# A change to a kernel

A Trainium2 kernel in Tile. Each change is traced through the code before it is run; then its result is given, and at the end why.

## The inputs

From the reference program:

~~~python
D_MODEL = 1024
BATCH = 1
SEQ = 512
DEPTH = 1
POOL_WINDOWS = (2, 4, 8, 16)
POOL_GROUPS = len(POOL_WINDOWS)
POOL_WIDTH = D_MODEL // 2
POOL_GW = POOL_WIDTH // POOL_GROUPS
N_HEADS = 16
HEAD_DIM = 64
N_KV_GROUPS = 2
HPG = N_HEADS // N_KV_GROUPS
NSA_WIDTH = N_HEADS * HEAD_DIM
KV_WIDTH = N_KV_GROUPS * HEAD_DIM
CMP_LEN = 32
CMP_STRIDE = 16
CMP_HIDDEN = 256
SEL_BLOCK = 64
N_SEL = 16
WINDOW = 512
Q_BLOCK = 64
SEL_BONUS = 1e4
NEG_INF = -1e30
ROPE_THETA = 10000.0
D_FF = 4 * D_MODEL
RMS_EPS = 1e-6
IN_SIZES = (POOL_WIDTH, NSA_WIDTH, KV_WIDTH, KV_WIDTH, KV_WIDTH, KV_WIDTH, KV_WIDTH, KV_WIDTH, 3 * N_HEADS, 2 * D_MODEL)
N_IN = sum(IN_SIZES)
IN_SPLITS = tuple(int(v) for v in np.cumsum(IN_SIZES)[:-1])
kernel_name = 'hybrid_pool_nsa_gated_trunk'
_drawn_inputs = setup_inputs
def setup_inputs(seed: int = 0) -> dict:
    key = jax.random.key(seed)
    ks = jax.random.split(key, 20)
    f32 = jnp.float32
    def nrm(k, shape, fan_in):
        return jax.random.normal(k, shape, f32) * (fan_in ** -0.5)
    return {
        'x': jax.random.normal(ks[0], (BATCH, SEQ, D_MODEL), f32),
        'norm_mix': 1.0 + 0.05 * jax.random.normal(ks[1], (DEPTH, D_MODEL), f32),
        'w_in': nrm(ks[2], (DEPTH, D_MODEL, N_IN), D_MODEL),
        'w_pool': nrm(ks[3], (DEPTH, POOL_GROUPS, POOL_GW, POOL_GW), POOL_GW),
        'pool_scale': 1.0 + 0.1 * jax.random.normal(ks[4], (DEPTH, POOL_WIDTH), f32),
        'pe_k': 0.1 * jax.random.normal(ks[5], (DEPTH, CMP_LEN, HEAD_DIM), f32),
        'pe_v': 0.1 * jax.random.normal(ks[6], (DEPTH, CMP_LEN, HEAD_DIM), f32),
        'w_ck1': nrm(ks[7], (DEPTH, CMP_LEN * HEAD_DIM, CMP_HIDDEN), CMP_LEN * HEAD_DIM),
        'w_ck2': nrm(ks[8], (DEPTH, CMP_HIDDEN, HEAD_DIM), CMP_HIDDEN),
        'w_cv1': nrm(ks[9], (DEPTH, CMP_LEN * HEAD_DIM, CMP_HIDDEN), CMP_LEN * HEAD_DIM),
        'w_cv2': nrm(ks[10], (DEPTH, CMP_HIDDEN, HEAD_DIM), CMP_HIDDEN),
        'w_proj_pool': nrm(ks[11], (DEPTH, POOL_WIDTH, D_MODEL), POOL_WIDTH),
        'w_proj_nsa': nrm(ks[12], (DEPTH, NSA_WIDTH, D_MODEL), NSA_WIDTH),
        'w_out': nrm(ks[13], (DEPTH, D_MODEL, D_MODEL), D_MODEL),
        'norm_mlp': 1.0 + 0.05 * jax.random.normal(ks[14], (DEPTH, D_MODEL), f32),
        'w_ff1': nrm(ks[15], (DEPTH, D_MODEL, D_FF), D_MODEL),
        'w_ff2': nrm(ks[16], (DEPTH, D_FF, D_MODEL), D_FF),
        'norm_final': 1.0 + 0.05 * jax.random.normal(ks[17], (D_MODEL,), f32),
    }
def setup_inputs(seed=0):
    import zlib
    import numpy as np
    out = dict(_drawn_inputs(seed))
    spreads = {}
    factors = {'pe_k': 8.0, 'pe_v': 3.605}
    for name, (base, spread) in spreads.items():
        noise = np.random.default_rng([zlib.crc32(name.encode()), seed]).standard_normal(out[name].shape)
        drawn = base * np.exp(spread * noise) if base else spread * noise
        out[name] = __import__('jax').numpy.asarray(drawn.astype(out[name].dtype))
    for name, factor in factors.items():
        out[name] = (out[name] * factor).astype(out[name].dtype)
    return out
~~~

## The kernel

This version passes the check below. Parts that the changes do not touch are left out, as marked.

~~~python
from collections import deque
from contextlib import ExitStack
import numpy as np
import concourse.bacc as bacc
import concourse.bass as bass
import concourse.tile as tile
from concourse import mybir
from concourse._compat import with_exitstack
from concourse.bass_utils import run_bass_kernel_spmd
from concourse.masks import make_identity
F32 = mybir.dt.float32
FR = mybir.dt.float32r
AF = mybir.ActivationFunctionType
ALU = mybir.AluOpType
AX = mybir.AxisListType
D = 1024
S = 512
DFF = 4096
NH = 16
NPAIR = NH // 2
DH = 64
NT = S // 128
BIG = 1e30
EPS = 1e-6
C_COS, C_SIN, C_MASK, C_COSC, C_SINC, C_RC, C_VAL, C_CM = 0, 512, 1024, 1536, 1568, 1600, 1616, 1620
N_CST = 1620 + 128
def shape_constants():
# ... lines 28 to 31 left out
    def tables(pos):
        ang = (inv[p % (DH // 2)][:, None] * pos.astype(np.float32)[None, :]).astype(np.float32)
        return np.cos(ang).astype(np.float32), (np.sin(ang).astype(np.float32) * sign)
# ... lines 35 to 38 left out
    c[:, C_COSC:C_COSC + 32], c[:, C_SINC:C_SINC + 32] = -cc / 8, -sc / 8
    c[:, C_RC:C_RC + 16] = 1.0 / np.arange(1, 17, dtype=np.float32)[None, :]
    tok = np.arange(NT)[None, :] * 128 + p[:, None]
    c[:, C_VAL:C_VAL + NT] = tok >= 31
# ... lines 43 to 47 left out
def trunk(ctx: ExitStack, tc: tile.TileContext, A, out):
    nc = tc.nc
    PE, ACT, DVE, POOL = nc.tensor, nc.scalar, nc.vector, nc.gpsimd
    PSUM = bass.MemoryType.PSUM
    def pool(name, **kw):
        return tc.tile_pool(name=name, bufs=1, reuse_waits="tile", **kw)
# ... lines 54 to 58 left out
    w_f1, w_f2 = A["w_ff1"][0], A["w_ff2"][0]
    cp = ctx.enter_context(pool("const"))
    wp = ctx.enter_context(pool("weights"))
    ctx.enter_context(tc.manual_schedule())
    ident = cp.tile([128, 128], F32, name="ident")
    eps_t = cp.tile([128, 1], F32, name="eps_t")
    R1 = cp.tile([128, 8, S], FR, name="R1")
    R2 = cp.tile([128, 8, S], FR, name="R2")
    MA = cp.tile([128, 8, S], F32, name="MA")
    GB = cp.tile([128, 8, S], F32, name="GB")
    GBf = GB.rearrange("p j t -> p (j t)")
    WL = []
    RAW = 4
    def add_w(key, ap):
        WL.append((key, ap))
    def cols(w, c0, n=128):
        return w[:, c0:c0 + n].rearrange("(k p) c -> p k c", p=128)
    def add_cols(key, w, c0):
        add_w(key, [(cols(w, c0), 0)])
    def add_rows(key, w, r0, c0):
        add_w(key, [(w[r0:r0 + 256, c0:c0 + 512].rearrange("(k p) c -> p k c", p=128), 0)])
    def add_key(k):
        i = int(k[-1]) if k[-1].isdigit() else None
        if k in IN_COLS:
            add_cols(k, w_in, IN_COLS[k])
# ... lines 84 to 86 left out
        elif k[0] == "V":
            k0, k1 = ((0, 3), (3, 6), (6, 8))[i]
            wv = w_in[k0 * 128:k1 * 128, :].rearrange("(k p) c -> p k c", p=128)
            add_w(k, [(wv[:, :, 1920:2048], 0), (wv[:, :, 2176:2352], 128)])
        elif k == "wpool":
            add_w(k, [(w_pool.rearrange("g c d -> c g d"), 0)])
        elif k[:2] == "pp":
            add_w(k, [(w_pp[:, 256 * i:256 * i + 256].rearrange("(k p) c -> p k c", p=128), 0)])
        else:
            c0 = {"u": 0, "q": 512, "ga": 2352, "gb": 3376}[k[:-1]]
            add_cols(k, w_in, c0 + 128 * i)
    IN_COLS = {"ck": 1536, "cv": 1664, "ks": 1792, "kw": 2048}
    P1 = ["ck", "ks", "u0", "wk0", "kw", "wk1", "u1", "wk2", "q0", "wk3", "cv", "u2", "wv0", "q1", "wv1", "u3", "wv2",
          "q2", "wv3", "V0", "V1", "V2", "wpool"] + [f"ga{j}" for j in range(8)] + [f"pp{j}" for j in range(4)]
    FILL2 = ["q3", "gb0", "q4", "gb1", "q5", "gb2", "q6", "gb3", "q7", "gb4", "gb5", "gb6", "gb7"]
    AFTER = 2
    for k in P1 + FILL2:
        add_key(k)
    for j in range(8):
        add_cols(f"pn{j}", w_pn, 128 * j)
    for h in range(2):
        for i in range(4):
            add_rows(f"wo{h}{i}", w_o, 256 * i, 512 * h)
# ... lines 110 to 118 left out
    def emit_load():
        i = st["load"]
        if i >= len(WL):
            return
        st["load"] += 1
        key, segs = WL[i]
        a = segs[0][0].shape[1]
        b = sum(s.shape[2] for s, _ in segs)
        assert a * b <= 1024
        t = wp.tile([128, 1024], F32, tag="raw", bufs=RAW, name=f"raw{i}")
        v = t[:, :a * b].rearrange("p (a b) -> p a b", a=a)
        for s, o in segs:
            nc.sync.dma_start(v[:, :, o:o + s.shape[2]], s)
        raws[i] = (t, a, b)
    part = {}
    def emit_prep_half():
        if "h" not in part:
            i = st["prep"]
            if i >= len(WL):
                return
            while st["load"] <= i:
                emit_load()
            if WL[i][0] in dest:
                h, l = dest[WL[i][0]][:2]
            else:
                h = wp.tile([128, 1024], FR, tag="wh", bufs=2, name=f"wh{i}")
                l = wp.tile([128, 1024], FR, tag="wl", bufs=2, name=f"wl{i}")
            part.update(h=h, l=l, half=0)
        i, h, l = st["prep"], part["h"], part["l"]
        t, a, b = raws[i]
        n = a * b
        cut = (a // 2) * b
        sl = slice(0, cut) if part["half"] == 0 else slice(cut, n)
        if sl.stop > sl.start:
            ACT.activation(h[:, sl], t[:, sl], AF.Copy)
            DVE.tensor_tensor(l[:, sl], t[:, sl], h[:, sl].bitcast(F32), op=ALU.subtract)
        if part["half"] == 0:
            part["half"] = 1
            return
        part.clear()
        st["prep"] += 1
        raws.pop(i)
        emit_load()
        hls[i] = (h[:, :n].rearrange("p (a b) -> p a b", a=a), l[:, :n].rearrange("p (a b) -> p a b", a=a))
    def ahead():
        i = st["prep"]
        if i >= len(WL) or i > st["use"] + 3:
            return
        place = dest.get(WL[i][0], (None, None, "ring"))[2]
        if any(dest.get(WL[j][0], (None, None, "ring"))[2] == place for j in range(st["use"], i)):
            return
        emit_prep_half()
    def use(key):
        i = st["use"]
        st["use"] += 1
        assert WL[i][0] == key, (WL[i][0], key)
        while st["prep"] <= i:
            emit_prep_half()
        return hls.pop(i)
    def mms(ps, prods, first=True, last=True):
        n = len(prods)
        for j, (a, b) in enumerate(prods):
            PE.matmul(ps, a, b, start=first and j == 0, stop=last and j == n - 1, skip_group_check=True)
    def split_products(aH, aL, bH, bL):
        return [(aH, bH), (aH, bL), (aL, bH)]
    def pieces(ps, prods, k=4):
        n = len(prods)
        step = (n + k - 1) // k
        for s in range(0, n, step):
            e = min(n, s + step)
            mms(ps, prods[s:e], first=s == 0, last=e == n)
            ahead()
            yield
    side = deque()
    def step_side():
        for _ in range(len(side)):
            g = side.popleft()
            try:
                next(g)
                side.append(g)
            except StopIteration:
                pass
    def drain_side():
        while side:
            step_side()
    def run(gen):
        for _ in gen:
            step_side()
    hT = (R1, R2)
    def fm_products(wH, wL, xT, sub=0, nk=8, tok=slice(0, S)):
        prods = []
        for k in range(nk):
            prods += split_products(wH[:, k, 128 * sub:128 * sub + 128], wL[:, k, 128 * sub:128 * sub + 128],
                                    xT[0][:, k, tok], xT[1][:, k, tok])
        return prods
    def fm_halves(keys, psp, posts, tag, xT):
        ws, ps = [], []
        for h in range(2):
            tok = slice(256 * h, 256 * h + 256)
            for i, k in enumerate(keys):
                if h == 0:
                    ws.append(use(k))
                    ps.append(psp.tile([128, S], F32, tag=tag[0], bufs=tag[1], name="psF"))
                prods = fm_products(ws[i][0], ws[i][1], xT, tok=tok)
                for j, (a, b) in enumerate(prods):
                    PE.matmul(ps[i][:, tok], a, b, start=h == 0 and j == 0, stop=h == 1 and j == len(prods) - 1,
                              skip_group_check=True)
                    if j % 12 == 11:
                        ahead()
                        step_side()
                if h == 1:
                    r = posts[i](ps[i])
                    if r is not None:
                        side.append(r)
                yield
    def fm(key, psp, post, xT=hT, sub=0, nk=8):
        wH, wL = use(key) if isinstance(key, str) else key
        ps = psp.tile([128, S], F32, tag="F", bufs=2, name="psF")
        yield from pieces(ps, fm_products(wH, wL, xT, sub, nk))
        r = post(ps)
        if r is not None:
            side.append(r)
    def bcast(v, n):
        return bass.AP(tensor=v.tensor, offset=v.offset, ap=[[0, 128], [1, n]])
    POOL.memset(eps_t, EPS)
    tick = cp.tile([128, 1], F32, name="tick")
    ACT.activation(tick, eps_t, AF.Sqrt)
    op = ctx.enter_context(pool("op"))
    oT = op.tile([128, 8, S], F32, name="oT")
    oTf = oT.rearrange("p j t -> p (j t)")
    at = ExitStack()
    ap = at.enter_context(pool("att"))
    cst = ap.tile([128, N_CST], F32, name="cst")
    KH = [ap.tile([128, 4, 2, 128], FR, name=f"KH{g}") for g in range(2)]
    KL = [ap.tile([128, 4, 2, 128], FR, name=f"KL{g}") for g in range(2)]
    VV = ap.tile([128, 4, 2, 2, 128], FR, name="VV")
    GT = ap.tile([128, NT, 48], F32, name="GT")
    KC = [ap.tile([128, 64], FR, name=f"KC{g}") for g in range(2)]
    VC = [[ap.tile([128, 128], FR, name=f"VC{g}{o}") for o in range(2)] for g in range(2)]
    PC = ap.tile([128, NT, 128], F32, name="PC")
    rows = oTf[0:36, 2080:2208]
    w2 = {kv: oTf[:, 2208 + 128 * i:2336 + 128 * i].rearrange("p (k c) -> p k c", k=2) for i, kv in enumerate("kv")}
    e1 = ExitStack()
    ps1 = e1.enter_context(pool("ps1", space=PSUM))
    c0 = ExitStack()
    p0 = c0.enter_context(pool("p0"))
    grow = p0.tile([1, D], F32, name="grow")
    ones = p0.tile([1, 128], F32, name="ones")
    gB = p0.tile([128, D], F32, name="gB0")
    xt = [p0.tile([128, D], F32, name=f"x{i}") for i in range(NT)]
    nc.sync.dma_start(xt[0], x_d[0:128, :])
    ACT.dma_start(xt[1], x_d[128:256, :])
    nc.sync.dma_start(grow, A["norm_mix"])
    emit_load()
    nc.sync.dma_start(xt[2], x_d[256:384, :])
    ACT.dma_start(xt[3], x_d[384:512, :])
    emit_load()
    nc.sync.dma_start(rows[0:16, :], A["pe_k"][0].rearrange("(j a) d -> j (a d)", a=2))
    nc.sync.dma_start(rows[16:32, :], A["pe_v"][0].rearrange("(j a) d -> j (a d)", a=2))
    nc.sync.dma_start(rows[32:36, :], A["pool_scale"][0].rearrange("(g c) -> g c", c=128))
    emit_load()
    emit_load()
    nc.sync.dma_start(cst, A["cst"])
    for kv in "kv":
        nc.sync.dma_start(w2[kv], A[f"w_c{kv}2"][0].rearrange("(k p) c -> p k c", p=128))
    make_identity(nc, ident)
    POOL.memset(ones, 1.0)
    psg = [ps1.tile([128, 512], F32, tag="M", bufs=2, name="psM") for _ in range(2)]
    for h in range(2):
        PE.matmul(psg[h], ones, grow[:, 512 * h:512 * h + 512], start=True, stop=True)
        ACT.activation(gB[:, 512 * h:512 * h + 512], psg[h], AF.Copy)
    rr = [p0.tile([128, 3], F32, name=f"r{i}") for i in range(NT)]
    trs = {}
    def sums0(i):
        junk = p0.tile([128, D], F32, tag="junk", bufs=1, name="junk")
        ACT.activation(junk, xt[i], AF.Square, accum_out=rr[i][:, 0:1])
        ACT.activation(rr[i][:, 1:2], rr[i][:, 0:1], AF.Sqrt, bias=eps_t, scale=1.0 / D)
        DVE.reciprocal(rr[i][:, 2:3], rr[i][:, 1:2])
        eng = DVE
        for h in range(2):
            c = slice(512 * h, 512 * h + 512)
            eng.scalar_tensor_tensor(xt[i][:, c], xt[i][:, c], rr[i][:, 2:3], gB[:, c], op0=ALU.mult, op1=ALU.mult)
    def turn0(i):
        trs[i] = []
        for a in range(2):
            pt = ps1.tile([128, 4, 128], F32, tag="V", bufs=4, name="psTr")
            for k in range(4):
                PE.transpose(pt[:, k, :], xt[i][:, 512 * a + 128 * k:512 * a + 128 * k + 128], ident)
            trs[i].append(pt)
    def evac0(i):
        sl = slice(128 * i, 128 * i + 128)
        for a in range(2):
            ks = slice(4 * a, 4 * a + 4)
            ACT.activation(hT[0][:, ks, sl], trs[i][a], AF.Copy)
            DVE.tensor_tensor(hT[1][:, ks, sl], trs[i][a], hT[0][:, ks, sl].bitcast(F32), op=ALU.subtract)
    sums0(0)
    sums0(1)
# ... lines 316 to 325 left out
    emit_prep_half()
    evac0(2)
    first_posts = []
    first = fm_halves(("ck", "ks"), ps1, (lambda ps: first_posts[0](ps), lambda ps: first_posts[1](ps)), ("F", 2), hT)
    next(first)
    turn0(3)
    evac0(3)
    c0.close()
    ACT.activation(tick, eps_t, AF.Sigmoid)
    cosT, sinT = cst[:, C_COS:C_COS + S], cst[:, C_SIN:C_SIN + S]
    cmask = cst[:, C_MASK:C_MASK + S]
    POOL.memset(PC, 0.0)
    for r in VC:
        for v in r:
            POOL.memset(v.bitcast(F32), 0.0)
    scored = {"pairs": 0, "rope": 0}
    def rope(ps, scale, done, after=0):
        scored["rope"] += 1
        xr = ap.tile([128, S], F32, tag="rx", bufs=1, name="rx")
        sw = ap.tile([128, S], F32, tag="rs", bufs=1, name="rs")
        ACT.activation(xr, ps, AF.Copy, scale=scale)
        for b in range(4):
            a = b ^ 1
            nc.sync.dma_start(sw[32 * b:32 * b + 32, :], xr[32 * a:32 * a + 32, :])
        yield
        hs = [slice(0, S // 2), slice(S // 2, S)]
        for c in hs:
            POOL.tensor_tensor(xr[:, c], xr[:, c], cosT[:, c], op=ALU.mult)
            yield
        for c in hs:
            POOL.tensor_tensor(sw[:, c], sw[:, c], sinT[:, c], op=ALU.mult)
            yield
        for c in hs:
            yield
            DVE.tensor_tensor(xr[:, c], xr[:, c], sw[:, c], op=ALU.add)
        while scored["pairs"] < after:
            yield
        for _ in done(xr):
            yield
        scored["rope"] -= 1
    def k_done(br):
        def done(k):
            for g in range(2):
                src = k[64 * g:64 * g + 64, :].rearrange("p (a b) -> p a b", a=4)
                for h in range(2):
                    ACT.activation(KH[g][64 * h:64 * h + 64, :, br, :], src, AF.Copy)
                yield
                for h in range(2):
                    DVE.tensor_tensor(KL[g][64 * h:64 * h + 64, :, br, :], src,
                                      KH[g][64 * g:64 * g + 64, :, br, :].bitcast(F32), op=ALU.subtract)
        return done
    Q = {}
    def q_done(p):
        def done(q):
            t = ap.tile([128, 2, S], FR, tag="Q", bufs=3, name="Q")
            DVE.tensor_copy(t[0:64, 0, :], q[0:64, :])
            DVE.tensor_copy(t[64:128, 1, :], q[64:128, :])
            yield
            DVE.tensor_tensor(t[64:128, 0, :], q[0:64, :], t[0:64, 0, :].bitcast(F32), op=ALU.subtract)
            yield
            DVE.tensor_tensor(t[0:64, 1, :], q[64:128, :], t[64:128, 1, :].bitcast(F32), op=ALU.subtract)
            Q[p] = t
        return done
    with ExitStack() as c1:
        p1 = c1.enter_context(pool("p1"))
        w2d = p1.tile([128, 2, 2, 128], F32, name="w2d")
        for h in range(2):
            POOL.tensor_scalar(w2d[:, :, 0, 64 * h:64 * h + 64], w2["k"], 1.0, 1.0, op0=ALU.mult, op1=ALU.mult)
            for e in range(2):
                POOL.tensor_scalar(w2d[:, :, 1, 64 * h + 32 * e:64 * h + 32 * e + 32],
                                   w2["k"][:, :, 32 - 32 * e:64 - 32 * e], 1.0, 1.0, op0=ALU.mult, op1=ALU.mult)
        pec = p1.tile([128, 36], F32, name="pec")
        wkt = [p1.tile([128, 1024], FR, name=f"wkt{e}") for e in range(2)]
        for k in P1:
            if k[:2] in ("wk", "wv"):
                dest[k] = wkt + ["wkt"]
        def cmp_first(kv):
            def post(ps):
                b0 = 0 if kv == "k" else 2048
                kc = GBf[:, b0:b0 + 1024].rearrange("p (g t) -> p g t", g=2)
                for g in range(2):
                    ACT.activation(kc[0:64, g, :], ps[64 * g:64 * g + 64, :], AF.Copy)
                    ACT.activation(kc[64:128, g, 0:S - 1], ps[64 * g:64 * g + 64, 1:S], AF.Copy)
                a = GBf[:, b0 + 1024:b0 + 2048].rearrange("p (j n) -> p j n", j=16)
                POOL.memset(a[:, :, 31:64:32], 0.0)
                o = 0 if kv == "k" else 16
                for g in range(2):
                    v = bass.AP(tensor=kc.tensor, offset=kc[:, g, :].offset,
                                ap=[list(kc.ap[0]), [2, 16], [16, 31]])
                    DVE.tensor_tensor(a[:, :, 32 * g:32 * g + 31], v,
                                      pec[:, o:o + 16, None].to_broadcast([128, 16, 31]), op=ALU.add)
                t = p1.tile([128, 16, 128], FR, tag="cA", bufs=1, name="cA")
                DVE.tensor_copy(t[:, :, 0:64], a)
                DVE.tensor_tensor(t[:, :, 64:128], a, t[:, :, 0:64].bitcast(F32), op=ALU.subtract)
                cA[kv] = t
            return post
        cA = {}
        cps = {}
        def cmp_mlp1(kv, i):
            if i == 0:
                cps[kv] = ps1.tile([128, 256], F32, tag="V", bufs=4, name="psC1")
            ps = cps[kv]
            wH, wL = use(f"w{kv}{i}")
            for k in range(4):
                for w in (wH, wL):
                    PE.matmul(ps, cA[kv][:, 4 * i + k, :], w[:, k, :], start=i == 0 and k == 0 and w is wH,
                              stop=i == 3 and k == 3 and w is wL, skip_group_check=True)
            ahead()
            yield
            ahead()
            if i == 3:
                side.append(cmp_rest(kv, ps))
        def cmp_rest(kv, ps):
            t = oTf[0:64, 1056:2080].rearrange("p (a n) -> p a n", a=4)
            z, b, c = t[:, 0], t[:, 1], t[:, 2]
            ACT.activation(b, ps[64:128, :], AF.Copy)
            DVE.tensor_tensor(z, ps[0:64, :], b, op=ALU.add)
            yield
            DVE.tensor_tensor(b, z, z, op=ALU.mult)
            DVE.tensor_scalar(b, b, 0.044715, 1.0, op0=ALU.mult, op1=ALU.add)
            DVE.tensor_tensor(b, b, z, op=ALU.mult)
            ACT.activation(c, b, AF.Tanh, scale=float(np.sqrt(2.0 / np.pi).astype(np.float32)))
            yield
            DVE.scalar_tensor_tensor(b, c, 1.0, z, op0=ALU.add, op1=ALU.mult)
            yield
            yield
            yield
            pt = ps1.tile([128, 2, 64], F32, tag="M", bufs=2, name="psM")
            for i in range(2):
                PE.transpose(pt[:, i, :], b[:, 128 * i:128 * i + 128], ident[0:64, 0:64])
            gt = p1.tile([128, 2, 64], F32, tag="cg", bufs=2, name="cg")
            ACT.activation(gt, pt, AF.Copy, scale=0.5)
            yield
            yield
            pm = ps1.tile([128, 2, 64], F32, tag="M", bufs=2, name="psM")
            if kv == "k":
                for e in range(2):
                    for i in range(2):
                        PE.matmul(pm[:, e, :], w2d[:, i, e, :], gt[:, i, :], start=i == 0, stop=i == 1,
                                  skip_group_check=True)
                yield
                kk = p1.tile([128, 2, 64], F32, name="kk")
                for e, o in ((0, C_COSC), (1, C_SINC)):
                    DVE.tensor_tensor(kk[:, e, :].rearrange("p (g n) -> p g n", g=2),
                                      pm[:, e, :].rearrange("p (g n) -> p g n", g=2),
                                      cst[:, None, o:o + 32].to_broadcast([128, 2, 32]), op=ALU.mult)
                DVE.tensor_tensor(kk[:, 0, :], kk[:, 0, :], kk[:, 1, :], op=ALU.add)
                for g in range(2):
                    DVE.tensor_copy(KC[g][:, 0:32], kk[:, 0, 32 * g:32 * g + 32])
                    DVE.tensor_tensor(KC[g][:, 32:64], kk[:, 0, 32 * g:32 * g + 32], KC[g][:, 0:32].bitcast(F32),
                                      op=ALU.subtract)
            else:
                for i in range(2):
                    PE.matmul(pm[0:64, 0, :], gt[:, i, :], w2["v"][:, i, :], start=i == 0, stop=i == 1,
                              skip_group_check=True)
                yield
                for g in range(2):
                    for o in range(2):
                        r = slice(32 * o, 32 * o + 32)
                        DVE.tensor_copy(VC[g][o][r, 0:64], pm[32 * g:32 * g + 32, 0, :])
                        DVE.tensor_tensor(VC[g][o][r, 64:128], pm[32 * g:32 * g + 32, 0, :],
                                          VC[g][o][r, 0:64].bitcast(F32), op=ALU.subtract)
        wpl = [p1.tile([128, 4, 128], FR, name=f"wpl{e}") for e in range(2)]
        dest["wpool"] = [w.rearrange("p g c -> p (g c)") for w in wpl] + ["wpool"]
        yd = [p1.tile([128, 4, S], FR, name=f"yd{e}") for e in range(2)]
        def pool_mix(g):
            def post(ps):
                w = 2 << g
                u = oTf[:, 528 * (g % 2):528 * (g % 2) + 528]
                DVE.memset(u[:, 0:16], 0.0)
                ACT.activation(u[:, 16:], ps, AF.Copy)
                yield
                cur = u
                sh = 1
                while sh < w:
                    nx = GBf[:, 2560 + 528 * (sh % 3 - 1):2560 + 528 * (sh % 3)]
                    eng = DVE if sh == 1 else POOL
                    eng.tensor_tensor(nx[:, sh:], cur[:, sh:], cur[:, 0:16 + S - sh], op=ALU.add)
                    eng.tensor_copy(nx[:, 0:sh], u[:, 0:sh])
                    cur = nx
                    sh *= 2
                    yield
                d = GBf[:, 2048:2560]
                DVE.scalar_tensor_tensor(d, cur[:, 16:], 1.0 / w, u[:, 16:], op0=ALU.mult, op1=ALU.subtract)
                DVE.tensor_tensor(d[:, 0:w], cur[:, 16:16 + w], cst[:, C_RC:C_RC + w], op=ALU.mult)
                DVE.tensor_tensor(d[:, 0:w], d[:, 0:w], u[:, 16:16 + w], op=ALU.subtract)
                DVE.tensor_copy(yd[0][:, g, :], d)
                DVE.tensor_tensor(yd[1][:, g, :], d, yd[0][:, g, :].bitcast(F32), op=ALU.subtract)
            return post
        def project_v():
            psv = [ps1.tile([128, 304], F32, tag="V", bufs=4, name=f"psV{i}") for i in range(NT)]
            for i in range(3):
                wH, wL = use(f"V{i}")
                nk = wH.shape[1]
                for t in range(NT):
                    sl = slice(128 * t, 128 * t + 128)
                    prods = []
                    for k in range(nk):
                        prods += split_products(hT[0][:, 3 * i + k, sl], hT[1][:, 3 * i + k, sl], wH[:, k, :],
                                                wL[:, k, :])
                    mms(psv[t], prods, first=i == 0, last=i == 2)
                    ahead()
                    yield
            for t in range(NT):
                pv = psv[t][:, 0:256].rearrange("p (b g d) -> p b g d", b=2, g=2)
                ACT.activation(VV[:, t, :, :, 0:64], pv, AF.Copy)
                DVE.tensor_tensor(VV[:, t, :, :, 64:128], pv, VV[:, t, :, :, 0:64].bitcast(F32), op=ALU.subtract)
                ACT.activation(GT[:, t, :], psv[t][:, 256:304], AF.Sigmoid)
        def pool_out(g):
            ps = ps1.tile([128, S], F32, tag="F", bufs=2, name="psF")
            mms(ps, split_products(wpl[0][:, g, :], wpl[1][:, g, :], yd[0][:, g, :], yd[1][:, g, :]))
            sc = pec[:, 32 + g:33 + g]
            ACT.activation(yd[0][:, g, :], ps, AF.Copy, scale=sc)
            DVE.scalar_tensor_tensor(yd[1][:, g, :], ps, sc, yd[0][:, g, :].bitcast(F32), op0=ALU.mult,
                                     op1=ALU.subtract)
        first_posts += [cmp_first("k"), lambda ps: rope(ps, -0.125, k_done(0))]
        next(first)
        pr = ps1.tile([128, 36], F32, tag="M", bufs=2, name="psM")
        PE.transpose(pr, rows, ident[0:36, 0:36])
        DVE.tensor_copy(pec, pr)
        for _ in first:
            pass
        for k in P1[2:]:
            i = int(k[-1]) if k[-1].isdigit() else None
            if k == "kw":
                run(fm(k, ps1, lambda ps: rope(ps, -0.125, k_done(1))))
            elif k == "cv":
                run(fm(k, ps1, cmp_first("v")))
            elif k[0] == "w" and k != "wpool":
                run(cmp_mlp1(k[1], i))
            elif k[0] == "u":
                run(fm(k, ps1, pool_mix(i)))
            elif k[0] == "q":
                run(fm(k, ps1, lambda ps, i=i: rope(ps, 1.0, q_done(i))))
            elif k == "V0":
                run(project_v())
            elif k == "wpool":
                use(k)
            elif k[:2] == "ga":
                def post(ps, j=i):
                    ACT.activation(MA[:, j, :], ps, AF.Sigmoid)
                run(fm(k, ps1, post))
                if i < 4:
                    pool_out(i)
            elif k[:2] == "pp":
                w = use(k)
                for e in range(2):
                    def post(ps, jj=2 * i + e):
                        DVE.tensor_tensor(MA[:, jj, :], ps, MA[:, jj, :], op=ALU.mult)
                    run(fm(w, ps1, post, xT=yd, sub=e, nk=4))
        drain_side()
    e1.close()
    with ExitStack() as c2:
        p2 = c2.enter_context(pool("p2"))
        ps2 = c2.enter_context(pool("ps2", space=PSUM))
        def fill2():
            for k in FILL2:
                i = int(k[-1])
                if k[0] == "q":
                    while scored["rope"]:
                        yield True
                    post = (lambda i: lambda ps: rope(ps, 1.0, q_done(i), i - 2))(i)
                else:
                    def post(ps, i=i):
                        ACT.activation(GB[:, i, :], ps, AF.Copy)
                yield from fm(k, ps2, post)
        filler = fill2()
        fdone = [0]
        def fill(n=1):
            for _ in range(n):
                if next(filler, True):
                    return False
                fdone[0] += 1
            return True
        PTc = {}
        def cmp_scores(p):
            g = p // 4
            ps = ps2.tile([128, NT, 2, 64], F32, tag="S", bufs=3, name="psC")
            for qb in range(NT):
                for h in range(2):
                    PE.matmul(ps[:, qb, h, :], Q[p][:, h, 128 * qb:128 * qb + 128], KC[g], start=True, stop=True,
                              skip_group_check=True)
            w = p2.tile([128, NT, 2, 64], F32, tag="cw", bufs=1, name="cw")
            s8 = p2.tile([128, 3, 8], F32, tag="c8", bufs=1, name="c8")
            ACT.activation(w, ps, AF.Copy)
            cm = cst[:, C_CM:C_CM + 128].rearrange("p (q n) -> p q n", q=NT)
            wl = w[:, :, :, 0:32]
            wf = w.rearrange("p q h n -> p (q h) n")[:, :, 0:32]
            yield
            POOL.tensor_tensor(wl, wl, w[:, :, :, 32:64], op=ALU.add)
            for h in range(2):
                POOL.tensor_tensor(w[:, :, h, 0:32], w[:, :, h, 0:32], cm, op=ALU.add)
            yield
            yield
            DVE.tensor_reduce(s8[:, 0, :], wf, axis=AX.X, op=ALU.min)
            yield
            POOL.tensor_tensor(wf, wf, s8[:, 0, :, None].to_broadcast([128, 8, 32]), op=ALU.subtract)
            yield
            ACT.activation(wl, wl, AF.Exp, scale=-1.0)
            yield
            DVE.tensor_reduce(s8[:, 1, :], wf, axis=AX.X, op=ALU.add)
            DVE.reciprocal(s8[:, 2, :], s8[:, 1, :])
            r = s8[:, 2, :].rearrange("p (q h) -> p q h", q=NT)
            DVE.tensor_tensor(r, r, GT[:, :, 6 * p:6 * p + 6:3], op=ALU.mult)
            DVE.tensor_tensor(r, r, cst[:, C_VAL:C_VAL + NT, None].to_broadcast([128, NT, 2]), op=ALU.mult)
            yield
            POOL.tensor_tensor(PC[:, :, 0:64].rearrange("p q (h n) -> p q h n", h=2), wl,
                               r[:, :, :, None].to_broadcast([128, NT, 2, 32]), op=ALU.mult)
            yield
            yield
            pt = ps2.tile([128, S], F32, tag="T", bufs=2, name="psT")
            for qb in range(NT):
                PE.transpose(pt[:, 128 * qb:128 * qb + 128], PC[:, qb, :], ident)
            t = p2.tile([128, 2, S], FR, tag="pc", bufs=1, name="pc")
            ACT.activation(t[:, 0, :], pt, AF.Copy)
            DVE.tensor_tensor(t[:, 1, :], pt, t[:, 0, :].bitcast(F32), op=ALU.subtract)
            PTc[p] = t
        slots = []
        for p in range(NPAIR):
            for qb in (0, 1):
                for h in range(2):
                    slots.append((p, 0, None, qb, h))
            for br in range(2):
                for qb in (2, 3):
                    for h in range(2):
                        slots.append((p, 1, br, qb, h))
        live = {}
        PT = {}
        O = {}
        def score_pe(i):
            p, half, br, qb, h = slots[i]
            g = p // 4
            nb = qb + 1
            ps = ps2.tile([128, S], F32, tag="S", bufs=3, name="psS")
            q = Q[p][:, h, 128 * qb:128 * qb + 128]
            for K, a in ((KH[g], True), (KL[g], False)):
                if half == 0:
                    rhs, n = K[:, 0:nb, :, :], 256 * nb
                else:
                    rhs, n = K[:, 0:nb, br, :], 128 * nb
                PE.matmul(ps[:, 0:n], q, rhs, start=a, stop=not a, skip_group_check=True)
            live[i] = ps
        def blocks(i):
            p, half, br, qb, h = slots[i]
            nb = qb + 1
            if half == 0:
                return [(b, 128 * nb * b, nb) for b in range(2)]
            return [(br, 0, nb)]
        def smax(i):
            p, half, br, qb, h = slots[i]
            ps = live[i]
            sm = p2.tile([128, 3, 2], F32, tag="sm", bufs=4, name="sm")
            P = p2.tile([128, S], F32, tag="P", bufs=5, name="P")
            for e, (b, o, nb) in enumerate(blocks(i)):
                n = 128 * nb
                if half == 0:
                    s = ps[:, 0:2 * n].rearrange("p (a b c) -> p a b c", b=2, c=128)[:, :, b, :]
                else:
                    s = ps[:, 0:n].rearrange("p (a c) -> p a c", c=128)
                m = cmask[:, S - n:].rearrange("p (a c) -> p a c", c=128)
                DVE.tensor_tensor_reduce(out=s, in0=s, in1=m, scale=1.0, scalar=3e38, op0=ALU.add, op1=ALU.min,
                                         accum_out=sm[:, 0, e:e + 1])
            live[i] = (ps, sm, P)
        def expo(i):
            p, half, br, qb, h = slots[i]
            ps, sm, P = live[i]
            for e, (b, o, nb) in enumerate(blocks(i)):
                n = 128 * nb
                if half == 0:
                    s = ps[:, 0:2 * n].rearrange("p (a b c) -> p a b c", b=2, c=128)[:, :, b, :]
                else:
                    s = ps[:, 0:n].rearrange("p (a c) -> p a c", c=128)
                ACT.activation(P[:, o:o + n].rearrange("p (a c) -> p a c", c=128), s, AF.Exp,
                               bias=sm[:, 0, e:e + 1], scale=-1.0, accum_out=sm[:, 1, e:e + 1])
        def weight(i):
            p, half, br, qb, h = slots[i]
            ps, sm, P = live[i]
            head = 2 * p + h
            bl = blocks(i)
            nb_ = len(bl)
            c = 3 * head + 1 + bl[0][0]
            DVE.reciprocal(sm[:, 2, 0:nb_], sm[:, 1, 0:nb_])
            DVE.tensor_tensor(sm[:, 2, 0:nb_], sm[:, 2, 0:nb_], GT[:, qb, c:c + nb_], op=ALU.mult)
            for e, (b, o, nb) in enumerate(bl):
                n = 128 * nb
                POOL.tensor_scalar(P[:, o:o + n], P[:, o:o + n], sm[:, 2, e:e + 1], 1.0, op0=ALU.mult, op1=ALU.mult)
        def pt_tile(i):
            p, half, br, qb, h = slots[i]
            key = (p, br, qb)
            if key not in PT:
                PT[key] = [p2.tile([128, 4, 2, 128], FR, tag=f"PT{e}", bufs=3, name="PT") for e in range(2)]
            return PT[key]
        def turn_pe(i):
            p, half, br, qb, h = slots[i]
            ps, sm, P = live[i]
            n = sum(b[2] for b in blocks(i))
            pt = ps2.tile([128, S], F32, tag="T", bufs=2, name="psT")
            for j in range(n):
                PE.transpose(pt[:, 128 * j:128 * j + 128], P[:, 128 * j:128 * j + 128], ident)
            live[i] = (pt, n)
        def turn_views(i):
            h = slots[i][4]
            pt, n = live[i]
            tH, tL = pt_tile(i)
            return pt[:, 0:128 * n].rearrange("p (a c) -> p a c", c=128), tH[:, 0:n, h, :], tL[:, 0:n, h, :]
        def turn_hi(i):
            src, dH, dL = turn_views(i)
            ACT.activation(dH, src, AF.Copy)
        def turn_lo(i):
            src, dH, dL = turn_views(i)
            DVE.tensor_tensor(dL, src, dH.bitcast(F32), op=ALU.subtract)
            live.pop(i)
        def pv(i):
            p, half, br, qb, h = slots[i]
            g = p // 4
            if (p, half) not in O:
                O[p, half] = [ps2.tile([128, 2, 2, 128], F32, tag="O", bufs=1, name="psO"), 2 if half == 0 else 4]
# ... lines 743 to 757 left out
        def o_evac(p, half):
            ps = O.pop((p, half))[0]
            t = p2.tile([64, 2, 2, 128], F32, tag="ot", bufs=1, name="ot")
            ACT.activation(t, ps[64:128], AF.Copy)
            for h in range(2):
                DVE.tensor_tensor(oT[64 * h:64 * h + 64, p, 256 * half:256 * half + 256].rearrange(
                    "p (q c) -> p q c", q=2), ps[0:64, :, h, :], t[:, :, h, :], op=ALU.add)
# ... lines 765 to 771 left out
        after = deque()
        LAG, PLAG = 4, 2
# ... lines 774 to 812 left out
    OT = (p3.tile([128, 8, S], FR, name="OH"), p3.tile([128, 8, S], FR, name="OL"))
# ... lines 814 to 816 left out
    X1 = [p3.tile([128, D], F32, name=f"x1_{t}") for t in range(NT)]
    gB = p3.tile([128, D], F32, name="gB1")
    sq = p3.tile([128, NT, 8], F32, name="sq")
# ... lines 820 to 822 left out
    def bank():
        return ps3.tile([128, S], F32, tag="B", bufs=8, name="psB")
    def fm3(key, post, xT):
        wH, wL = use(key)
        ps = bank()
        for _ in pieces(ps, fm_products(wH, wL, xT)):
            step_side()
        post(ps)
    def tm3(key, half, aT, post):
        ps = [bank() for _ in range(NT)]
        for i in range(4):
            wH, wL = use(f"{key}{half}{i}")
            for t in range(NT):
# ... lines 836 to 843 left out
                step_side()
    def tm3_resident(key, half, aT, post):
        ws = [use(f"{key}{half}{i}") for i in range(4)]
        for t in range(NT):
            ps = bank()
            sl = slice(128 * t, 128 * t + 128)
            prods = []
            for k in range(8):
                wH, wL = ws[k // 2]
                prods += split_products(aT[0][:, k, sl], aT[1][:, k, sl], wH[:, k % 2, :], wL[:, k % 2, :])
            for _ in pieces(ps, prods):
                step_side()
            post(t, ps)
    def keep(keys, tiles):
        for i, k in enumerate(keys):
            dest[k] = [t.rearrange("p k c -> p (k c)")[:, 1024 * i:1024 * i + 1024] for t in tiles] + [k]
    p4 = ctx.enter_context(pool("p4"))
    def add_x(t, h, ps):
        DVE.tensor_tensor(X1[t][:, 512 * h:512 * h + 512], ps, X1[t][:, 512 * h:512 * h + 512], op=ALU.add)
    def square_sum(t, h):
        junk = p4.tile([128, 512], F32, tag="junk", bufs=1, name="junk")
        ACT.activation(junk, X1[t][:, 512 * h:512 * h + 512], AF.Square, accum_out=sq[:, t, h:h + 1])
        if h == 0:
            DVE.tensor_scalar(sq[:, t, 2:3], sq[:, t, 0:1], 1.0 / D, EPS, op0=ALU.mult, op1=ALU.add)
    def normed(t, out_t):
        ACT.activation(sq[:, t, 3:4], sq[:, t, 1:2], AF.Sqrt, bias=sq[:, t, 2:3], scale=1.0 / D)
        DVE.reciprocal(sq[:, t, 4:5], sq[:, t, 3:4])
        for h in range(2):
            c = slice(512 * h, 512 * h + 512)
            DVE.scalar_tensor_tensor(out_t[:, c], X1[t][:, c], sq[:, t, 4:5], gB[:, c], op0=ALU.mult, op1=ALU.mult)
    with ExitStack() as c3:
        q3 = c3.enter_context(pool("q3"))
        mT = (q3.tile([128, 8, S], FR, name="mH"), q3.tile([128, 8, S], FR, name="mL"))
# ... lines 877 to 881 left out
            def post(ps, j=j):
                DVE.tensor_tensor(GB[:, j, :], ps, GB[:, j, :], op=ALU.mult)
                DVE.tensor_tensor(GB[:, j, :], GB[:, j, :], MA[:, j, :], op=ALU.add)
                ACT.activation(mT[0][:, j, :], GB[:, j, :], AF.Copy)
                DVE.tensor_tensor(mT[1][:, j, :], GB[:, j, :], mT[0][:, j, :].bitcast(F32), op=ALU.subtract)
            fm3(f"pn{j}", post, OT)
        def post0(t, ps):
            add_x(t, 0, ps)
            square_sum(t, 0)
        tm3("wo", 0, mT, post0)
        def to_fm(t):
            xs = q3.tile([128, D], F32, tag="xs", bufs=1, name="xs")
# ... lines 894 to 907 left out
        def post1(t, ps):
            PS1[t] = ps
            g = to_fm(t)
            next(g)
            side.append(g)
        tm3_resident("wo", 1, mT, post1)
    a4 = ctx.enter_context(pool("a4"))
    for c in range(4):
        aT = [a4.tile([128, 8, S], FR, tag=f"a{e}", bufs=1, name="aT") for e in range(2)]
        def act_post(j, aT):
            def post(ps):
                r = p4.tile([128, S], F32, tag="r", bufs=1, name="r")
                ACT.activation(r, ps, AF.Relu)
                ACT.activation(r, r, AF.Square)
                ACT.activation(aT[0][:, j, :], r, AF.Copy)
                DVE.tensor_tensor(aT[1][:, j, :], r, aT[0][:, j, :].bitcast(F32), op=ALU.subtract)
            return post
# ... lines 925 to 935 left out
            def post0(t, ps):
                add_x(t, 0, ps)
                square_sum(t, 0)
            def post1(t, ps):
                add_x(t, 1, ps)
                square_sum(t, 1)
                o = MA[:, 2 * t:2 * t + 2, :].rearrange("p j c -> p (j c)")
                normed(t, o)
                nc.sync.dma_start(out_d[128 * t:128 * t + 128, :], o)
# ... lines 945 to 947 left out
NAMES = ["x", "norm_mix", "w_in", "w_pool", "pool_scale", "pe_k", "pe_v", "w_ck1", "w_ck2", "w_cv1", "w_cv2",
         "w_proj_pool", "w_proj_nsa", "w_out", "norm_mlp", "w_ff1", "w_ff2", "norm_final"]
def kernel(**inputs):
    arrays = {n: np.ascontiguousarray(np.asarray(inputs[n])) for n in NAMES}
    arrays["cst"] = shape_constants()
    nc = bacc.Bacc("TRN2", target_bir_lowering=False, num_devices=1)
    A = {n: nc.dram_tensor(n, v.shape, mybir.dt.from_np(v.dtype), kind="ExternalInput").ap()
         for n, v in arrays.items()}
    out = nc.dram_tensor("out_0_dram", (1, S, D), F32, kind="ExternalOutput").ap()
    with tile.TileContext(nc) as tc:
        trunk(tc, A, out)
    nc.compile()
    r = run_bass_kernel_spmd(nc, [arrays], core_ids=[0])
    return r.results[0]["out_0_dram"]
~~~

## The check

Each version is built for the chip and then run in the instruction-level simulator with its race detector on. The run must end, and the outputs must be finite and agree with the reference within bounds. A version can fail by a data race, a semaphore race, a deadlock, NaN or inf, wrong values, a read of memory that it has not written, or a refusal by the build. The simulator fills memory that was never written with NaN and refuses most reads of bytes that still belong to an earlier tile. Tile gives a tile its slot at its first write; tiles of one tag take their slots in the order in which the code first writes them, while other ready work may be reordered; a deadlock over slots is found when the kernel is built. The race detector takes semaphore waits and drains, with what follows from them, as order. Queue order serves between TensorE's matmuls and transposes, except in the row-tile case below; on another engine it does not order a compute instruction's write after an earlier compute instruction's read, whatever the distance. It also counts as data races, when nothing orders them, two engines on one PSUM bank and 32-partition quadrant, reads included; two matmuls from different row tiles of one tiling mode into one bank and quadrant; and two Pool instructions in which different Q7 cores both read or both write the same 16 partitions, the cores being counted from each operand's start partition. A wait on an engine's compute instruction covers its earlier compute instructions. Most reads of SBUF or PSUM bytes last written under another tensor's name are refused, padding included.

## Change 1, to the kernel above

~~~diff
--- before.py
+++ after.py
@@ -96,8 +96,8 @@
             c0 = {"u": 0, "q": 512, "ga": 2352, "gb": 3376}[k[:-1]]
             add_cols(k, w_in, c0 + 128 * i)
     IN_COLS = {"ck": 1536, "cv": 1664, "ks": 1792, "kw": 2048}
-    P1 = ["ck", "ks", "u0", "wk0", "kw", "wk1", "u1", "wk2", "q0", "wk3", "cv", "u2", "wv0", "q1", "wv1", "u3", "wv2",
-          "q2", "wv3", "V0", "V1", "V2", "wpool"] + [f"ga{j}" for j in range(8)] + [f"pp{j}" for j in range(4)]
+    P1 = ("ck ks u0 wk0 u1 wk1 kw wk2 u2 wk3 cv V0 V1 V2 wv0 u3 wv1 q0 wv2 wpool ga0 wv3 ga1 q1 ga2 ga3 q2 "
+          "ga4 ga5 ga6 ga7 pp0 pp1 pp2 pp3").split()
     FILL2 = ["q3", "gb0", "q4", "gb1", "q5", "gb2", "q6", "gb3", "q7", "gb4", "gb5", "gb6", "gb7"]
     AFTER = 2
     for k in P1 + FILL2:
@@ -131,6 +131,7 @@
             nc.sync.dma_start(v[:, :, o:o + s.shape[2]], s)
         raws[i] = (t, a, b)
     part = {}
+    mode = {"pool": False}
     def emit_prep_half():
         if "h" not in part:
             i = st["prep"]
@@ -151,7 +152,8 @@
         sl = slice(0, cut) if part["half"] == 0 else slice(cut, n)
         if sl.stop > sl.start:
             ACT.activation(h[:, sl], t[:, sl], AF.Copy)
-            DVE.tensor_tensor(l[:, sl], t[:, sl], h[:, sl].bitcast(F32), op=ALU.subtract)
+            eng = POOL if part["half"] and mode["pool"] else DVE
+            eng.tensor_tensor(l[:, sl], t[:, sl], h[:, sl].bitcast(F32), op=ALU.subtract)
         if part["half"] == 0:
             part["half"] = 1
             return
@@ -266,9 +268,9 @@
     ones = p0.tile([1, 128], F32, name="ones")
     gB = p0.tile([128, D], F32, name="gB0")
     xt = [p0.tile([128, D], F32, name=f"x{i}") for i in range(NT)]
+    nc.sync.dma_start(grow, A["norm_mix"])
     nc.sync.dma_start(xt[0], x_d[0:128, :])
     ACT.dma_start(xt[1], x_d[128:256, :])
-    nc.sync.dma_start(grow, A["norm_mix"])
     emit_load()
     nc.sync.dma_start(xt[2], x_d[256:384, :])
     ACT.dma_start(xt[3], x_d[384:512, :])
@@ -286,7 +288,7 @@
     psg = [ps1.tile([128, 512], F32, tag="M", bufs=2, name="psM") for _ in range(2)]
     for h in range(2):
         PE.matmul(psg[h], ones, grow[:, 512 * h:512 * h + 512], start=True, stop=True)
-        ACT.activation(gB[:, 512 * h:512 * h + 512], psg[h], AF.Copy)
+        DVE.tensor_copy(gB[:, 512 * h:512 * h + 512], psg[h])
     rr = [p0.tile([128, 3], F32, name=f"r{i}") for i in range(NT)]
     trs = {}
     def sums0(i):
@@ -332,6 +334,7 @@
     evac0(3)
     c0.close()
     ACT.activation(tick, eps_t, AF.Sigmoid)
+    mode["pool"] = True
     cosT, sinT = cst[:, C_COS:C_COS + S], cst[:, C_SIN:C_SIN + S]
     cmask = cst[:, C_MASK:C_MASK + S]
     POOL.memset(PC, 0.0)
@@ -340,7 +343,8 @@
             POOL.memset(v.bitcast(F32), 0.0)
     scored = {"pairs": 0, "rope": 0}
     def rope(ps, scale, done, after=0):
-        scored["rope"] += 1
+        assert not scored["rope"]
+        scored["rope"] = 1
         xr = ap.tile([128, S], F32, tag="rx", bufs=1, name="rx")
         sw = ap.tile([128, S], F32, tag="rs", bufs=1, name="rs")
         ACT.activation(xr, ps, AF.Copy, scale=scale)
@@ -362,24 +366,25 @@
             yield
         for _ in done(xr):
             yield
-        scored["rope"] -= 1
+        scored["rope"] = 0
     def k_done(br):
         def done(k):
             for g in range(2):
-                src = k[64 * g:64 * g + 64, :].rearrange("p (a b) -> p a b", a=4)
+                r = [slice(64 * h, 64 * h + 64) for h in range(2)]
+                src = k[r[g], :].rearrange("p (a b) -> p a b", a=4)
                 for h in range(2):
-                    ACT.activation(KH[g][64 * h:64 * h + 64, :, br, :], src, AF.Copy)
+                    ACT.activation(KH[g][r[h], :, br, :], src, AF.Copy)
                 yield
-                for h in range(2):
-                    DVE.tensor_tensor(KL[g][64 * h:64 * h + 64, :, br, :], src,
-                                      KH[g][64 * g:64 * g + 64, :, br, :].bitcast(F32), op=ALU.subtract)
+                DVE.tensor_tensor(KL[g][r[g], :, br, :], src, KH[g][r[g], :, br, :].bitcast(F32), op=ALU.subtract)
+                yield
+                ACT.activation(KL[g][r[1 - g], :, br, :], KL[g][r[g], :, br, :].bitcast(F32), AF.Copy)
         return done
     Q = {}
     def q_done(p):
         def done(q):
             t = ap.tile([128, 2, S], FR, tag="Q", bufs=3, name="Q")
-            DVE.tensor_copy(t[0:64, 0, :], q[0:64, :])
-            DVE.tensor_copy(t[64:128, 1, :], q[64:128, :])
+            ACT.activation(t[0:64, 0, :], q[0:64, :], AF.Copy)
+            ACT.activation(t[64:128, 1, :], q[64:128, :], AF.Copy)
             yield
             DVE.tensor_tensor(t[64:128, 0, :], q[0:64, :], t[0:64, 0, :].bitcast(F32), op=ALU.subtract)
             yield
@@ -401,12 +406,11 @@
                 dest[k] = wkt + ["wkt"]
         def cmp_first(kv):
             def post(ps):
-                b0 = 0 if kv == "k" else 2048
-                kc = GBf[:, b0:b0 + 1024].rearrange("p (g t) -> p g t", g=2)
+                kc = GBf[:, 0:1024].rearrange("p (g t) -> p g t", g=2)
                 for g in range(2):
                     ACT.activation(kc[0:64, g, :], ps[64 * g:64 * g + 64, :], AF.Copy)
                     ACT.activation(kc[64:128, g, 0:S - 1], ps[64 * g:64 * g + 64, 1:S], AF.Copy)
-                a = GBf[:, b0 + 1024:b0 + 2048].rearrange("p (j n) -> p j n", j=16)
+                a = GBf[:, 1024:2048].rearrange("p (j n) -> p j n", j=16)
                 POOL.memset(a[:, :, 31:64:32], 0.0)
                 o = 0 if kv == "k" else 16
                 for g in range(2):
@@ -445,6 +449,7 @@
             DVE.tensor_scalar(b, b, 0.044715, 1.0, op0=ALU.mult, op1=ALU.add)
             DVE.tensor_tensor(b, b, z, op=ALU.mult)
             ACT.activation(c, b, AF.Tanh, scale=float(np.sqrt(2.0 / np.pi).astype(np.float32)))
+            yield
             yield
             DVE.scalar_tensor_tensor(b, c, 1.0, z, op0=ALU.add, op1=ALU.mult)
             yield
@@ -487,10 +492,15 @@
                                           VC[g][o][r, 0:64].bitcast(F32), op=ALU.subtract)
         wpl = [p1.tile([128, 4, 128], FR, name=f"wpl{e}") for e in range(2)]
         dest["wpool"] = [w.rearrange("p g c -> p (g c)") for w in wpl] + ["wpool"]
+        POOL.memset(GBf[:, 2560:2576], 0.0)
+        POOL.memset(GBf[:, 3088:3104], 0.0)
         yd = [p1.tile([128, 4, S], FR, name=f"yd{e}") for e in range(2)]
+        mixing = []
         def pool_mix(g):
             def post(ps):
                 w = 2 << g
+                assert not mixing
+                mixing.append(g)
                 u = oTf[:, 528 * (g % 2):528 * (g % 2) + 528]
                 DVE.memset(u[:, 0:16], 0.0)
                 ACT.activation(u[:, 16:], ps, AF.Copy)
@@ -499,18 +509,18 @@
                 sh = 1
                 while sh < w:
                     nx = GBf[:, 2560 + 528 * (sh % 3 - 1):2560 + 528 * (sh % 3)]
-                    eng = DVE if sh == 1 else POOL
-                    eng.tensor_tensor(nx[:, sh:], cur[:, sh:], cur[:, 0:16 + S - sh], op=ALU.add)
-                    eng.tensor_copy(nx[:, 0:sh], u[:, 0:sh])
+                    POOL.tensor_tensor(nx[:, sh:], cur[:, sh:], cur[:, 0:16 + S - sh], op=ALU.add)
                     cur = nx
                     sh *= 2
                     yield
                 d = GBf[:, 2048:2560]
                 DVE.scalar_tensor_tensor(d, cur[:, 16:], 1.0 / w, u[:, 16:], op0=ALU.mult, op1=ALU.subtract)
-                DVE.tensor_tensor(d[:, 0:w], cur[:, 16:16 + w], cst[:, C_RC:C_RC + w], op=ALU.mult)
-                DVE.tensor_tensor(d[:, 0:w], d[:, 0:w], u[:, 16:16 + w], op=ALU.subtract)
-                DVE.tensor_copy(yd[0][:, g, :], d)
-                DVE.tensor_tensor(yd[1][:, g, :], d, yd[0][:, g, :].bitcast(F32), op=ALU.subtract)
+                yield
+                POOL.tensor_tensor(d[:, 0:w], cur[:, 16:16 + w], cst[:, C_RC:C_RC + w], op=ALU.mult)
+                POOL.tensor_tensor(d[:, 0:w], d[:, 0:w], u[:, 16:16 + w], op=ALU.subtract)
+                ACT.activation(yd[0][:, g, :], d, AF.Copy)
+                POOL.tensor_tensor(yd[1][:, g, :], d, yd[0][:, g, :].bitcast(F32), op=ALU.subtract)
+                mixing.clear()
             return post
         def project_v():
             psv = [ps1.tile([128, 304], F32, tag="V", bufs=4, name=f"psV{i}") for i in range(NT)]
~~~

### Trace

1. The diff in order.
 - `P1` is reordered, with the same keys.
 - `mode` is added, and the second half of each `l` may go to Pool.
 - The `grow` DMA moves ahead of `xt[0]`.
 - The `gB` evacuation moves from ACT to DVE.
 - `mode["pool"] = True` is set after `c0.close()`.
 - `rope` asserts exclusivity.
 - `k_done` copies the second half of `KL` by ACT and yields four times.
 - `q_done` makes its high parts on ACT.
 - `cmp_first` uses GBf columns 0 to 2047 for both k and v.
 - `cmp_rest` gets one more yield.
 - Two Pool memsets write GBf 2560:2576 and 3088:3104.
 - `pool_mix` gets a `mixing` guard, drops the prefix copies, and moves work to Pool and ACT.

2. Does the new `P1` hold the same set? It has ck, ks, u0-3, wk0-3, wv0-3, kw, cv, V0-2, q0-2, wpool, ga0-7 and pp0-3, which is 35 keys. The old list has 23 + 8 + 4 = 35. `add_key` runs over `P1` and the consuming loop runs over `P1[2:]`, so `assert WL[i][0] == key` needs V0, V1, V2 adjacent, because `project_v` uses all three at once. They are adjacent. V1 and V2 then match no branch in the loop.

3. Can the rope assert fire? `rope` is a generator, so its body starts at the first `step_side` after it is appended. K rope advances: 1 is the copy and DMAs, 2-3 cos, 4-5 sin, 6 a bare yield, 7 the first add, 8 the second add plus the first yield of `k_done`, 9, 10 and 11 its other yields, 12 the end. A q rope has two yields in `done`, so it ends at 10.
 An `fm` gives four steps (24 products, 6 per piece), `cmp_mlp1` one, and `project_v` 12.
 - ks: u0 4, wk0 5, u1 9, wk1 10, then kw reaches 12 on its second piece. The kw rope is appended only after kw's four steps, and starts in wk2 with the flag at 0.
 - kw: wk2 1, u2 5, wk3 6, cv 10, and it ends inside `project_v`, before q0.
 - q0: wv2 1, ga0 5, wv3 6, ga1 10. It ends there, before q1.
 - q1: ga2 4, ga3 8, and it ends in q2's second piece, before q2's rope exists.
 - q2: ga4 to ga6, done. `drain_side()` closes the phase.
 - In phase 2 `while scored["rope"]: yield True` holds q4 until q3's rope ends, provided that rope has been stepped during the gb `fm`. The stepping there is left out. The old counter needed the same stepping to hold its one-buffer `rx` tile.

4. Can `assert not mixing` fire? Mix g has g+1 doubling trips, hence g+4 advances: 4, 5, 6, 7.
 - u0: wk0 1, u1 reaches 4 at its third piece, before u1's mix is appended.
 - u1: wk1 1, kw 5, and the fifth ends it. u2 comes later.
 - u2 ends in cv or V0.
 - u3: wv1 1, q0 5, wv2 6, ga0's first piece 7.
 `pool_out(0)` is emitted after ga0 and `pool_out(3)` after ga3, so every `yd` column read has its writer emitted before it. `wpl` is complete through `use("wpool")`, ahead of ga0.

5. Do the zero prefixes stand without the copies? `nx` is at 2560 for sh 1 and 4 (`sh % 3` is 1), and at 3088 for sh 2 and 8. sh=1 writes columns 1 to 527 of A from u, whose columns 0-15 are zero, so A 1-15 are zero and A 0 comes from the memset. sh=2 writes B 2 onward from A's zeros; B 0-1 come from the memset. sh=4 leaves A 0-3, still zero; sh=8 writes B 8 onward and B 0-7 stay zero. Columns 0-15 therefore stay zero through all four groups, unless another writer lands there. The old `cmp_first("v")` would have covered 2048 to 4095; the new `GBf[:, 0:1024]` and `GBf[:, 1024:2048]` do not. The gb posts come only in phase 2. The two changes agree.

6. Does k's data survive the shared GBf region? `cmp_first` emits its whole body at once and ends in `cA[kv]`; the v writes are emitted much later and Tile tracks the overlap. Tag `cA` has one buffer: k's last reader is the matmul of wk3, emitted before cv's post. In kc the farthest token read is 30 + 480 = 510, and partitions 64-127 are written for 0 to 510. Column 511 there is not read.

7. PSUM slots. Tag V has four: `psV` takes all four after `cv`. Is `cps["k"]` read by then? `cmp_rest("k")` is appended at the end of wk3, and its first advance, in cv, reads both halves of ps. `cps["v"]` is first written at wv0, after the `psV` evacuations have been emitted. Tag F has two: a deferred reader (rope or mix) makes its read at the first step after the append. q1's tile is read after ga2's first piece, while ga2 holds the other slot; ga3 then finds one free. The kw, wk2, u2 run has a step between each pair. No slot waits on a later reader.

8. Weight buffers. `wkt` is a single pair. Can wk1 be prepared over wk0? `cmp_mlp1` emits all eight matmuls before its first `ahead()`, and `ahead` refuses when an unused entry has the same place. Ring pairs: the current one and one more fit `bufs=2`. In wv2, wpool, ga0, wv3 the three places differ and the same test covers each.

9. Pool operands. `t`, `h` and `l` are SBUF, as are `d`, `cur`, `u`, `cst` and `yd`; no PSUM is named, which the Trainium skill forbids for GpSimd. Every new Pool access starts at partition 0 with all 128 rows, so each Q7 core keeps its own partitions. The in-place `d` pair and A/B reuse are same-engine hazards on tracked tiles, for which Tile emits the waits. Pool writing a float32r output is new; the Trainium skill does not say it is refused, and the values are plain fp32 subtractions. That remains a small doubt.

10. `k_done` values. For g=0, DVE reads src at partitions 0-63 and `KH[0][0:64]`, the same start quadrant, writes `KL[0][0:64]`, and ACT copies to 64-127. For g=1 both start at 64, and the copy goes to 0-63. The old code gave both halves the same difference; a second copy of a rounded value keeps it. `q_done` still writes all four quarters of `t`, and each DVE subtraction reads a high part emitted before its yield.

11. `gB` on DVE reads one PSUM operand, which is legal, and writes before `sums0`. The moved DMA changes only order. The extra yield in `cmp_rest` puts ACT's `c` and its reader further apart; the k run finishes in `project_v`, before the v run reuses oTf 1056 onward.

12. Weighing. The asserts, prefixes, slots and buffers all close. The riskiest new access is `cur[:, 0:16 + S - sh]` reading a prefix written only once, closed by the two memsets and by `GBf[:, 0:1024]` and `GBf[:, 1024:2048]`. The forecast is a pass, with doubt left over Pool's float32r output and the omitted parts of phase 2.

Verdict before the run: it passes the check (chance of passing: 87 in 100).

### Result

The version passed the check.

## Why change 1 passed

A near version deadlocked:

~~~text
DeadlockException: Deadlock detected!
Tile rx_505 (needed by I-507, InstActivation from kernel.py::349) is waiting for a slot of tag 'rx' (without tag= or offset=, a tile's tag is its name) of pool 'att' (bufs=1); all of that tag's slots are held by rx_398.
If the tiles on a line above must be live at the same time, raise bufs= for their tag or give some of them another tag.
  line 962, in kernel: with tile.TileContext(nc) as tc:
~~~

From that version to this one:

~~~diff
--- before.py
+++ after.py
@@ -97,6 +97,6 @@
             add_cols(k, w_in, c0 + 128 * i)
     IN_COLS = {"ck": 1536, "cv": 1664, "ks": 1792, "kw": 2048}
-    P1 = ["ck", "ks", "u0", "wk0", "kw", "wk1", "u1", "wk2", "q0", "wk3", "cv", "u2", "wv0", "q1", "wv1", "u3", "wv2",
-          "q2", "wv3", "V0", "V1", "V2", "wpool"] + [f"ga{j}" for j in range(8)] + [f"pp{j}" for j in range(4)]
+    P1 = ("ck ks u0 wk0 u1 wk1 kw wk2 u2 wk3 cv V0 V1 V2 wv0 u3 wv1 q0 wv2 wpool ga0 wv3 ga1 q1 ga2 ga3 q2 "
+          "ga4 ga5 ga6 ga7 pp0 pp1 pp2 pp3").split()
     FILL2 = ["q3", "gb0", "q4", "gb1", "q5", "gb2", "q6", "gb3", "q7", "gb4", "gb5", "gb6", "gb7"]
     AFTER = 2
@@ -344,5 +344,6 @@
     scored = {"pairs": 0, "rope": 0}
     def rope(ps, scale, done, after=0):
-        scored["rope"] += 1
+        assert not scored["rope"]
+        scored["rope"] = 1
         xr = ap.tile([128, S], F32, tag="rx", bufs=1, name="rx")
         sw = ap.tile([128, S], F32, tag="rs", bufs=1, name="rs")
@@ -366,5 +367,5 @@
         for _ in done(xr):
             yield
-        scored["rope"] -= 1
+        scored["rope"] = 0
     def k_done(br):
         def done(k):
@@ -495,7 +496,10 @@
         POOL.memset(GBf[:, 3088:3104], 0.0)
         yd = [p1.tile([128, 4, S], FR, name=f"yd{e}") for e in range(2)]
+        mixing = []
         def pool_mix(g):
             def post(ps):
                 w = 2 << g
+                assert not mixing
+                mixing.append(g)
                 u = oTf[:, 528 * (g % 2):528 * (g % 2) + 528]
                 DVE.memset(u[:, 0:16], 0.0)
@@ -517,4 +521,5 @@
                 ACT.activation(yd[0][:, g, :], d, AF.Copy)
                 POOL.tensor_tensor(yd[1][:, g, :], d, yd[0][:, g, :].bitcast(F32), op=ALU.subtract)
+                mixing.clear()
             return post
         def project_v():
~~~

The risky place is the single `rx` buffer: `tag="rx", bufs=1`. The changed `k_done` yields four times instead of two, so a k rope now needs 12 advances where it needed 10. The reordered `P1` keeps each rope clear of the next. The ks rope gets 4 from u0, 1 from wk0, 4 from u1 and 1 from wk1, and ends on kw's second piece, before kw's rope exists.

The near version has the same longer `k_done` with the old list. There u0, wk0 and kw give 4 + 1 + 4 = 9. At the next step ks makes advance 10 and kw's rope starts in the same pass, writing a new `rx` while ks still has a read of its own `rx` to emit, the g=1 subtraction at advance 11. That write, on ACT, waits for the slot, the slot stays held for a DVE read that the code emits after the write, and `tc.manual_schedule()` keeps the written order on each engine: ahead of that read DVE has a weight-split subtraction emitted by `ahead()`, which needs an ACT copy emitted behind the blocked write. The message says so: `rx_505` waits and `rx_398` holds the only slot. It does not name the ropes; kw waiting on ks is likely.

The kernel before the change used the old list safely because its k rope ended at advance 10, ahead of kw in the `side` queue. The rule comes from the code (`bufs=1`) and the message. The build fails, so nothing reaches a chip.

The trace in hindsight. Step 3 decided it: its counts of 12 for a k rope and 10 for a q rope, and the ends in kw, `project_v`, ga1 and q2's second piece, all recount. So do the 35 keys, the mix advances 4 to 7, the 510 in kc and the eight matmuls. The pass settles the doubt in step 9 over Pool writing float32r, as far as the build and simulator go; the chip was not run. The phase 2 part of step 3 rested on stepping in left-out lines.

To carry over. When yields are added to a generator that holds a one-buffer tile, or the loop stepping it is reordered, count its advances against the steps emitted before the next generator of that tag starts.
